# A change to a kernel

A Trainium2 kernel in Tile. Each change is traced through the code before it is run; then its result is given, and at the end why.

## The inputs

From the reference program:

~~~python
D_MODEL = 1024
BATCH = 1
SEQ = 256
DEPTH = 2
DEC_BATCH = 1
DEC_SEQ = 512
PAST_LEN = 128
HEAD_DIM = 64
N_HEADS = D_MODEL // HEAD_DIM
N_HEADS_NA = N_HEADS // 4
N_HEADS_DIL = N_HEADS - N_HEADS_NA
D_NA = N_HEADS_NA * HEAD_DIM
D_DIL = N_HEADS_DIL * HEAD_DIM
GRID_W = 64
NA_ROWS = 8
NA_COLS = 16
NA_Q_COLS = 16
NA_K_COLS = NA_Q_COLS + NA_COLS
DIL_PATTERNS = ((128, 1), (512, 4), (2048, 16))
DIL_BLOCK = 64
N_EXPERTS = 16
EXPERT_FF = D_MODEL
CAPACITY_FACTOR = 2
RMS_EPS = 1e-6
kernel_name = 'hybrid_na_dilated_ec_encoder'
_drawn_inputs = setup_inputs
def setup_inputs(seed: int = 0) -> dict:
    key = jax.random.key(seed)
    ks = jax.random.split(key, 14)
    f32 = jnp.float32
    nrm = jax.random.normal
    return {
        'x_prompt': nrm(ks[0], (BATCH, SEQ, D_MODEL), f32),
        'x_sample': nrm(ks[1], (DEC_BATCH, DEC_SEQ, D_MODEL), f32),
        'norm1': 1.0 + 0.01 * nrm(ks[2], (DEPTH, D_MODEL), f32),
        'w_in': nrm(ks[3], (DEPTH, D_MODEL, 3 * D_MODEL), f32) * D_MODEL ** -0.5,
        'rpb': 0.1 * nrm(ks[4], (DEPTH, N_HEADS_NA, 2 * NA_ROWS - 1, 2 * NA_COLS - 1), f32),
        'gain_na': 1.0 + 0.01 * nrm(ks[5], (DEPTH, D_NA), f32),
        'gain_dil': 1.0 + 0.01 * nrm(ks[6], (DEPTH, D_DIL), f32),
        'w_out': nrm(ks[7], (DEPTH, D_MODEL, D_MODEL), f32) * D_MODEL ** -0.5,
        'norm2': 1.0 + 0.01 * nrm(ks[8], (DEPTH, D_MODEL), f32),
        'w_router': nrm(ks[9], (DEPTH, D_MODEL, N_EXPERTS), f32) * D_MODEL ** -0.5,
        'w_gate': nrm(ks[10], (DEPTH, N_EXPERTS, D_MODEL, EXPERT_FF), f32) * D_MODEL ** -0.5,
        'w_up': nrm(ks[11], (DEPTH, N_EXPERTS, D_MODEL, EXPERT_FF), f32) * D_MODEL ** -0.5,
        'w_down': nrm(ks[12], (DEPTH, N_EXPERTS, EXPERT_FF, D_MODEL), f32) * EXPERT_FF ** -0.5,
        'final_norm': 1.0 + 0.01 * nrm(ks[13], (D_MODEL,), f32),
    }
def setup_inputs(seed=0):
    import zlib
    import numpy as np
    out = dict(_drawn_inputs(seed))
    spreads = {}
    factors = {'norm1': 2.983, 'gain_na': 6.731, 'gain_dil': 5.375, 'norm2': 5.581, 'final_norm': 5.495}
    for name, (base, spread) in spreads.items():
        noise = np.random.default_rng([zlib.crc32(name.encode()), seed]).standard_normal(out[name].shape)
        drawn = base * np.exp(spread * noise) if base else spread * noise
        out[name] = __import__('jax').numpy.asarray(drawn.astype(out[name].dtype))
    for name, factor in factors.items():
        out[name] = (out[name] * factor).astype(out[name].dtype)
    return out
~~~

## The kernel

This version passes the check below. Parts that the changes do not touch are left out, as marked.

~~~python
from contextlib import ExitStack
import numpy as np
import concourse.bass as bass
import concourse.tile as tile
from concourse import mybir
F32 = mybir.dt.float32
F32R = mybir.dt.float32r
U32 = mybir.dt.uint32
AF = mybir.ActivationFunctionType
OP = mybir.AluOpType
AX = mybir.AxisListType
D = 1024
KT = D // 128
DEPTH = 2
HEADS = 16
DH = 64
NA_HEADS = 4
EXPERTS = 16
FF = 1024
EPS = 1e-6
SP, SS = 256, 512
NTOK = SS + SP
# ... lines 23 to 28 stand in the diff
class Stream:
# ... lines 30 to 36 stand in the diff
        first = len(self.raw)
        self.raw += [(g, i) for i in range(parts)]
        return first
    def prefetch(self, n):
        while self.loaded < min(n, len(self.load)):
            pool, src, parts, _ = self.load[self.loaded]
            t = pool.tile([128, parts * 2048], F32, name="raw")
# ... lines 44 to 63 stand in the diff
def drain(*gens):
    for g in gens:
        for _ in g:
            pass
def weave(main, side, share):
    due = 0.0
    for c in main:
        due += c * share
        while due > 0:
            d = next(side, None)
            if d is None:
                due = float("-inf")
            else:
                due -= d
        yield c
    yield from side
class Kernel:
    def __init__(self, ctx, tc, a):
        self.ctx, self.tc, self.nc, self.a = ctx, tc, tc.nc, a
        nc = self.nc
        self.const = ctx.enter_context(tc.tile_pool(name="const", bufs=1))
        self.dram = ctx.enter_context(tc.tile_pool(name="dram", bufs=1, space=bass.MemoryType.DRAM))
        self.hilo = ctx.enter_context(tc.tile_pool(name="hilo", bufs=3))
        ctx.enter_context(tc.manual_schedule())
        self.ident = self.const.tile([128, 128], F32, name="ident")
        nc.scalar.dma_start(self.ident, a["ident"])
        self.half = self.const.tile([128, 16], F32, name="half")
        nc.gpsimd.memset(self.half, -0.5)
        self.gcol = self.const.tile([128, DEPTH, KT], F32, name="gcol")
        nc.gpsimd.dma_start(self.gcol, a["gains"])
        self.wr = self.const.tile([128, DEPTH, KT, EXPERTS], F32, name="wr")
        nc.gpsimd.dma_start(self.wr, a["w_router"])
        self.xres = self.dram.tile([NTOK, D], F32, name="xres")
        self.table = self.dram.tile([NTOK, D], F32, name="table")
        self.ws = Stream(nc, self.hilo)
    def psum(self, tag, shape=(128, 512)):
        return self.pp.tile(list(shape), F32, name=tag, bufs=1 if tag in ("av", "o") else 2)
    def x_rows(self, l, tr, t):
        if l == 0:
            return self.a["x_sample" if tr == 0 else "x_prompt"][t * 128:(t + 1) * 128]
        r = tr * SS + t * 128
        return self.xres[r:r + 128]
    def rstd(self, pool, ss, n, scale):
        nc = self.nc
        v = pool.tile([128, n], F32, name="var")
        nc.vector.tensor_scalar(v, ss, scale, EPS, op0=OP.mult, op1=OP.add)
        r = pool.tile([128, n], F32, name="rstd")
        nc.gpsimd.tensor_tensor(r, v, self.half[:, :n], op=OP.pow)
        return r
    def bcast(self, pool, row, name):
        t = pool.tile([128, D], F32, name=name)
        self.nc.gpsimd.dma_start(t, bass.AP(tensor=row.tensor, offset=row.offset, ap=[[0, 128], [1, D]]))
        return t
    def norm_tile(self, pool, x, g, out):
        nc = self.nc
        ss = pool.tile([128, 1], F32, name="ss")
        nc.scalar.activation(out, x, AF.Square, accum_out=ss)
        r = self.rstd(pool, ss, 1, 1.0 / D)
# ... lines 122 to 128 stand in the diff
            x = pool.tile([128, D], F32, name="x", bufs=2)
            nc.scalar.dma_start(x, self.x_rows(l, tr, t))
            h = pool.tile([128, D], F32, name="xn", bufs=T)
            self.norm_tile(pool, x, g, h)
            xn.append(h)
            yield 0.1
        for k in range(KT):
# ... lines 136 to 142 stand in the diff
    def project(self, first, T, pool, hT, qk, vs):
# ... lines 144 to 150 stand in the diff
                out = [pool.tile([128, S], F32R, name=f"qk{j}", bufs=2) for j in range(4)]
                for a in range(2):
                    p = self.psum("pj")[:, :S]
                    for k in range(KT):
# ... lines 155 to 182 stand in the diff
        for k in range(KT):
# ... lines 184 to 335 stand in the diff
        for t in range(T):
            h = pool.tile([128, D], F32, name="h2", bufs=2)
            self.norm_tile(pool, xo[:, t, :], g, h)
            r = tr * SS + t * 128
            nc.gpsimd.dma_start(self.table[r:r + 128], h)
            yield 0.1
            for b in range(2):
                p = self.psum("tp")
                for k in range(4):
                    nc.tensor.transpose(p[:, k * 128:(k + 1) * 128], h[:, (4 * b + k) * 128:(4 * b + k + 1) * 128],
                                        self.ident)
                dst = hT[:, 4 * b:4 * b + 4, t * 128:(t + 1) * 128]
                src = p.rearrange("p (k c) -> p k c", k=4)
                if b:
                    nc.scalar.activation(dst, src, AF.Copy)
                else:
                    nc.vector.tensor_copy(dst, src)
                yield 0.45
        lg = self.psum("o", (128, T, EXPERTS))
        for t in range(T):
            for k in range(KT):
                nc.tensor.matmul(lg[:, t, :], hT[:, k, t * 128:(t + 1) * 128], self.wr[:, l, k, :],
                                 start=k == 0, stop=k == KT - 1)
            yield 1.7
        mx = pool.tile([128, T], F32, name="rmx")
        nc.vector.tensor_reduce(mx, lg, axis=AX.X, op=OP.max)
        e = pool.tile([128, T, EXPERTS], F32, name="re")
        nc.vector.tensor_tensor(e, lg, mx[:, :, None].to_broadcast([128, T, EXPERTS]), op=OP.subtract)
        nc.scalar.activation(e, e, AF.Exp)
        sm = pool.tile([128, T], F32, name="rsm")
        nc.vector.tensor_reduce(sm, e, axis=AX.X, op=OP.add)
        nc.vector.reciprocal(sm, sm)
        nc.vector.tensor_mul(e, e, sm[:, :, None].to_broadcast([128, T, EXPERTS]))
        yield 1.0
        p = self.psum("tp")
        for t in range(T):
            nc.tensor.transpose(p[:EXPERTS, t * 128:(t + 1) * 128], e[:, t, :], self.ident)
        aff = pool.tile([EXPERTS, S], F32, name="aff")
        nc.vector.tensor_copy(aff, p[:EXPERTS, :S])
        yield 0.5
        gv, iv = route
        c0, n = (0, CAP_S) if tr == 0 else (CAP_S, CAP_P)
        ix = pool.tile([EXPERTS, n], U32, name="ix")
        for i in range(n // 8):
            v = gv[:, c0 + 8 * i:c0 + 8 * i + 8]
            nc.vector.max(v, aff)
            nc.vector.max_index(ix[:, 8 * i:8 * i + 8], v, aff)
            nc.vector.match_replace(aff, v, aff, -1.0)
            yield 0.1
        nc.vector.tensor_scalar(iv[:, c0:c0 + n], ix, float(tr * SS), None, op0=OP.add)
        yield 0.1
    def experts(self, l, first, pool, gT, iT):
        nc = self.nc
        xT, sil, hT = {}, {}, {}
        def gather(e):
            x = pool.tile([CAP, D], F32, name="xe", bufs=2)
            nc.gpsimd.indirect_dma_start(out=x, out_offset=None, in_=self.table,
                                         in_offset=bass.IndirectOffsetOnAxis(ap=iT[:, e:e + 1], axis=0))
            return x
        def flip(x, name):
            hi = pool.tile([128, KT, CAP], F32R, name=name + "h", bufs=2 if name == "x" else 1)
            lo = pool.tile([128, KT, CAP], F32R, name=name + "l", bufs=2 if name == "x" else 1)
            for b in range(2):
                p = self.pp.tile([128, 4, CAP], F32, name="tp", bufs=2)
                for k in range(4):
                    c = (4 * b + k) * 128
                    nc.tensor.transpose(p[:, k, :], x[:, c:c + 128], self.ident[:CAP, :CAP])
                s = slice(4 * b, 4 * b + 4)
                nc.scalar.activation(hi[:, s, :], p, AF.Copy)
                nc.vector.tensor_sub(lo[:, s, :], p, hi[:, s, :].bitcast(F32))
            return hi, lo
        def product(c, x, ps):
            for i in range(4):
                hi, lo = self.ws.get(c + i)
                for kk in range(2):
                    k = 2 * i + kk
                    for w, (y, a) in enumerate(((x[0], hi), (x[0], lo), (x[1], hi))):
                        for b in range(2):
                            o = kk * D + b * 512
                            nc.tensor.matmul(ps[b], y[:, k, :], a[:, o:o + 512], start=k == 0 and w == 0,
                                             stop=k == KT - 1 and w == 2)
                yield i
        def acc(tag):
            return [self.pp.tile([CAP, 512], F32, name=tag + str(b)) for b in range(2)]
        xe = {0: gather(0)}
        xT[0] = flip(xe.pop(0), "x")
        c = first
        ups = None
        for e in range(EXPERTS + 1):
            if e < EXPERTS:
                gp = acc("g")
                if e + 1 < EXPERTS:
                    xe[e + 1] = gather(e + 1)
                for i in product(c, xT[e], gp):
                    if i == 0 and e > 0:
                        hT[e - 1] = flip(hid, "h")
                c += 4
                sl = pool.tile([CAP, FF], F32, name="sil", bufs=1)
                for b in range(2):
                    nc.scalar.activation(sl[:, b * 512:(b + 1) * 512], gp[b], AF.Silu)
            else:
                hT[e - 1] = flip(hid, "h")
            if e > 0:
                dp = acc("d")
                for i in product(c, hT[e - 1], dp):
                    if i == 1 and e + 1 < EXPERTS:
                        xT[e + 1] = flip(xe.pop(e + 1), "x")
                c += 4
                y = pool.tile([CAP, D], F32, name="ye", bufs=2)
                for b in range(2):
                    nc.scalar.activation(y[:, b * 512:(b + 1) * 512], dp[b], AF.Copy, scale=gT[:, e - 1:e])
                nc.gpsimd.indirect_dma_start(
                    out=self.xres, out_offset=bass.IndirectOffsetOnAxis(ap=iT[:, e - 1:e], axis=0),
                    in_=y, in_offset=None, compute_op=OP.add)
            elif EXPERTS > 1:
                xT[1] = flip(xe.pop(1), "x")
            if e < EXPERTS:
                up = acc("u")
                for i in product(c, xT[e], up):
                    pass
                c += 4
                hid = pool.tile([CAP, FF], F32, name="hid", bufs=1)
                for b in range(2):
                    s = slice(b * 512, (b + 1) * 512)
                    nc.vector.tensor_mul(hid[:, s], up[b], sl[:, s])
    def layer(self, l):
        nc, tc, a = self.nc, self.tc, self.a
        with ExitStack() as lay:
            small = lay.enter_context(tc.tile_pool(name="route", bufs=1))
            gv = small.tile([EXPERTS, CAP], F32, name="gv")
            iv = small.tile([EXPERTS, CAP], F32, name="iv")
            gT = small.tile([CAP, EXPERTS], F32, name="gT")
            iT = small.tile([CAP, EXPERTS], U32, name="iT")
# ... lines 469 to 494 stand in the diff
                nc.vector.tensor_copy(gT, p[:CAP, 0:EXPERTS])
                nc.vector.tensor_copy(iT, p[:CAP, EXPERTS:2 * EXPERTS])
            with ExitStack() as ex:
                self.pp = ex.enter_context(tc.tile_pool(name="pe", bufs=1, space=bass.MemoryType.PSUM,
                                                        reuse_waits="tile"))
                raw = ex.enter_context(tc.tile_pool(name="rawe", bufs=3, reuse_waits="tile"))
                act = ex.enter_context(tc.tile_pool(name="act", bufs=1, reuse_waits="tile"))
                order = [("w_gate", 0), ("w_up", 0)]
                for e in range(1, EXPERTS):
                    order += [("w_gate", e), ("w_down", e - 1), ("w_up", e)]
                order.append(("w_down", EXPERTS - 1))
                f = [self.ws.add(raw, a[n][l, e], 4, 2) for n, e in order]
                self.ws.prefetch(len(self.ws.load) - len(order) + 3)
                self.ws.convert(f[0] + 2)
                self.experts(l, f[0], act, gT, iT)
    def final(self):
        nc, tc = self.nc, self.tc
        with tc.tile_pool(name="fin", bufs=2, reuse_waits="tile") as pool:
            g = self.bcast(pool, self.a["final_norm"], "gf")
            for t in range(NTOK // 128):
                x = pool.tile([128, D], F32, name="x", bufs=3)
                nc.sync.dma_start(x, self.xres[t * 128:(t + 1) * 128])
                h = pool.tile([128, D], F32, name="xn", bufs=3)
                self.norm_tile(pool, x, g, h)
                o = self.a["y_sample"][t * 128:(t + 1) * 128] if t < SS // 128 else \
                    self.a["y_prompt"][t * 128 - SS:(t + 1) * 128 - SS]
                nc.scalar.dma_start(o, h)
def build(tc, aps):
    with ExitStack() as ctx:
        k = Kernel(ctx, tc, aps)
        for l in range(DEPTH):
            k.layer(l)
        k.final()
def alibi_slopes(n):
    import math
    def pow2(m):
        start = 2.0 ** (-8.0 / m)
        return [start ** (i + 1) for i in range(m)]
    if math.log2(n).is_integer():
        s = pow2(n)
    else:
        c = 2 ** int(math.floor(math.log2(n)))
        s = pow2(c) + pow2(2 * c)[0::2][:n - c]
    return np.asarray(s, dtype=np.float32)
def dilated_table():
    d = np.abs(np.arange(128)[:, None] - np.arange(TW)[None, :] + (SS - 128))
    c = (d <= 64).astype(np.int32) + ((d % 4 == 0) & (d <= 256)) + ((d % 16 == 0) & (d <= 1024))
    log = np.where(c > 0, np.log(np.maximum(c, 1)), 0.0).astype(np.float32)
    s = alibi_slopes(HEADS - NA_HEADS)
    b = -s[:, None, None] * d.astype(np.float32)[None] + log[None]
    return np.where(c[None] > 0, b, np.float32(BIG)).astype(np.float32)
def na_table(rpb):
    p, j = np.arange(128)[:, None], np.arange(TW)[None, :] - (SS - 128)
    ro = j // 64 - p // 64
    qc, kc = p % 64, j % 64
    w0 = np.clip(qc - 8, 0, 48)
    ok = (kc >= w0) & (kc < w0 + 16)
    t = rpb[:, :, np.clip(ro + 7, 0, 14), np.clip(kc - qc + 15, 0, 30)]
    out = np.full(t.shape, BIG, np.float32)
    out[:, :, ok] = t[:, :, ok]
    return out
def layout(i):
    A = {k: np.asarray(v) for k, v in i.items()}
    w = A["w_in"].reshape(DEPTH, KT, 128, 3 * D)
    units = np.empty((DEPTH, len(UNITS), 128, 2048), np.float32)
    for n, (kind, u) in enumerate(UNITS):
        if kind == "v":
            b = w[:, :, :, 2 * D + 256 * u:2 * D + 256 * (u + 1)].transpose(0, 2, 1, 3)
        else:
            b = np.stack([w[:, :, :, a * D + 128 * u:a * D + 128 * (u + 1)] for a in range(2)], 1)
            b = b.transpose(0, 3, 1, 2, 4)
        units[:, n] = b.reshape(DEPTH, 128, 2048)
    wo = A["w_out"].reshape(DEPTH, KT, 128, 4, 256).transpose(0, 3, 2, 1, 4).reshape(DEPTH, 4, 128, 2048)
    out = {
        "x_sample": A["x_sample"].reshape(SS, D), "x_prompt": A["x_prompt"].reshape(SP, D),
        "w_in": units, "w_out": wo,
        "tab_na": na_table(A["rpb"]), "tab_dil": dilated_table(),
        "ident": np.eye(128, dtype=np.float32),
        "norm1": A["norm1"], "norm2": A["norm2"], "final_norm": A["final_norm"].reshape(1, D),
        "gains": np.concatenate([A["gain_na"], A["gain_dil"]], 1).reshape(DEPTH, KT, 128).transpose(2, 0, 1),
        "w_router": A["w_router"].reshape(DEPTH, KT, 128, EXPERTS).transpose(2, 0, 1, 3),
    }
    for n in ("w_gate", "w_up", "w_down"):
        out[n] = A[n].reshape(DEPTH, EXPERTS, KT, 128, D).transpose(0, 1, 3, 2, 4).reshape(
            DEPTH, EXPERTS, 128, KT * D)
    return {k: np.ascontiguousarray(v) for k, v in out.items()}
def kernel(**inputs):
    import concourse.bacc as bacc
    from concourse.bass_utils import run_bass_kernel_spmd
# ... lines 584 to 586 left out
    for n, v in arrays.items():
        aps[n] = nc.dram_tensor(f"in_{n}", v.shape, mybir.dt.from_np(v.dtype), kind="ExternalInput").ap()
    aps["y_prompt"] = nc.dram_tensor("y_prompt", (SP, D), F32, kind="ExternalOutput").ap()
    aps["y_sample"] = nc.dram_tensor("y_sample", (SS, D), F32, kind="ExternalOutput").ap()
# ... lines 591 to 594 left out
    return y["y_prompt"].reshape(1, SP, D), y["y_sample"].reshape(1, SS, D)
~~~

## The check

Each version is built for the chip and then run in the instruction-level simulator with its race detector on. The run must end, and the outputs must be finite and agree with the reference within bounds. A version can fail by a data race, a semaphore race, a deadlock, NaN or inf, wrong values, a read of memory that it has not written, or a refusal by the build. The simulator fills memory that was never written with NaN and refuses most reads of bytes that still belong to an earlier tile. Tile gives a tile its slot at its first write; tiles of one tag take their slots in the order in which the code first writes them, while other ready work may be reordered; a deadlock over slots is found when the kernel is built. The race detector takes semaphore waits and drains, with what follows from them, as order. Queue order serves between TensorE's matmuls and transposes, except in the row-tile case below; on another engine it does not order a compute instruction's write after an earlier compute instruction's read, whatever the distance. It also counts as data races, when nothing orders them, two engines on one PSUM bank and 32-partition quadrant, reads included; two matmuls from different row tiles of one tiling mode into one bank and quadrant; and two Pool instructions in which different Q7 cores both read or both write the same 16 partitions, the cores being counted from each operand's start partition. A wait on an engine's compute instruction covers its earlier compute instructions. Most reads of SBUF or PSUM bytes last written under another tensor's name are refused, padding included.

## Change 1, to the kernel above

~~~diff
--- before.py
+++ after.py
@@ -23,6 +23,7 @@
 CAP_S, CAP_P = 2 * SS // EXPERTS, 2 * SP // EXPERTS
 CAP = CAP_S + CAP_P
 TW = 2 * SS - 128
+TILES = (SS // 128, SP // 128)
 BIG = -1.0e30
 UNITS = [("v", 0), ("qk", 0), ("qk", 1), ("v", 1), ("qk", 2), ("qk", 3),
          ("v", 2), ("qk", 4), ("qk", 5), ("v", 3), ("qk", 6), ("qk", 7)]
@@ -30,7 +31,7 @@
     def __init__(self, nc, hilo):
         self.nc, self.hilo = nc, hilo
         self.raw, self.parts, self.load = [], {}, []
-        self.loaded = self.split = 0
+        self.loaded = self.split = self.at = 0
     def add(self, pool, src, parts, ahead):
         g = len(self.load)
         self.load.append((pool, src, parts, ahead))
@@ -44,20 +45,28 @@
             self.nc.sync.dma_start(t, src)
             self.load[self.loaded] = (t,) + self.load[self.loaded][1:]
             self.loaded += 1
-    def convert(self, n):
-        nc = self.nc
-        while self.split < min(n, len(self.raw)):
-            g, i = self.raw[self.split]
+    def piece(self, cut):
+        nc = self.nc
+        if self.split >= len(self.raw):
+            return
+        g, i = self.raw[self.split]
+        if self.at == 0:
             self.prefetch(g + 1)
-            w = self.load[g][0][:, i * 2048:(i + 1) * 2048]
-            hi = self.hilo.tile([128, 2048], F32R, name="hi")
-            lo = self.hilo.tile([128, 2048], F32R, name="lo")
-            nc.scalar.activation(hi, w, AF.Copy)
-            nc.vector.tensor_sub(lo, w, hi.bitcast(F32))
-            self.parts[self.split] = (hi, lo)
+            self.parts[self.split] = [self.hilo.tile([128, 2048], F32R, name=n) for n in ("hi", "lo")]
+        n = 2048 // cut
+        hi, lo = (t[:, self.at:self.at + n] for t in self.parts[self.split])
+        w = self.load[g][0][:, i * 2048 + self.at:i * 2048 + self.at + n]
+        nc.scalar.activation(hi, w, AF.Copy)
+        nc.vector.tensor_sub(lo, w, hi.bitcast(F32))
+        self.at += n
+        if self.at == 2048:
+            self.at = 0
             self.split += 1
             if i == self.load[g][2] - 1:
                 self.prefetch(g + 1 + self.load[g][3])
+    def convert(self, n, cut=1):
+        while self.split < min(n, len(self.raw)):
+            self.piece(cut if self.at == 0 else 2048 // (2048 - self.at))
     def get(self, i, ahead=2):
         self.convert(i + 1 + ahead)
         return self.parts.pop(i)
@@ -122,7 +131,8 @@
         nc.vector.scalar_tensor_tensor(out, x, r, g, op0=OP.mult, op1=OP.mult)
     def norm1(self, l, tr, pool, hT):
         nc = self.nc
-        T = (SS if tr == 0 else SP) // 128
+        T = TILES[tr]
+        S = T * 128
         g = self.bcast(pool, self.a["norm1"][l:l + 1], "g1")
         xn = []
         for t in range(T):
@@ -136,7 +146,6 @@
             p = self.psum("tp")
             for t in range(T):
                 nc.tensor.transpose(p[:, t * 128:(t + 1) * 128], xn[t][:, k * 128:(k + 1) * 128], self.ident)
-            S = T * 128
             nc.scalar.activation(hT[0][:, k, :], p[:, :S], AF.Copy)
             nc.vector.tensor_sub(hT[1][:, k, :], p[:, :S], hT[0][:, k, :].bitcast(F32))
             yield 0.11 * T
@@ -144,7 +153,8 @@
         nc = self.nc
         S = T * 128
         for n, (kind, i) in enumerate(UNITS):
-            hi, lo = self.ws.get(first + n)
+            hi, lo = self.ws.get(first + n, 1 if n < len(UNITS) - 1 else 0)
+            self.units = n
             if kind == "qk":
                 hi = hi.rearrange("p (a k c) -> p a k c", a=2, k=KT)
                 lo = lo.rearrange("p (a k c) -> p a k c", a=2, k=KT)
@@ -155,28 +165,36 @@
                         nc.tensor.matmul(p, hi[:, a, k, :], hT[0][:, k, :], start=k == 0, stop=False)
                         nc.tensor.matmul(p, hi[:, a, k, :], hT[1][:, k, :], start=False, stop=False)
                         nc.tensor.matmul(p, lo[:, a, k, :], hT[0][:, k, :], start=False, stop=k == KT - 1)
-                        if k == 3:
-                            yield 0.25
+                        if k == 1:
+                            self.ws.piece(2)
+                        self.units += 1 / 16
+                        if k < KT - 1:
+                            yield 0.16 * T
                     h, r = out[2 * a], out[2 * a + 1]
                     s = DH ** -0.5 if a == 0 else 1.0
                     nc.scalar.activation(h, p, AF.Copy, scale=s)
                     nc.vector.scalar_tensor_tensor(r, p, s, h.bitcast(F32), op0=OP.mult, op1=OP.subtract)
                     if a == 1:
                         qk[i] = out
-                    yield 0.25
+                    yield 0.16 * T
             else:
                 hi = hi.rearrange("p (k c) -> p k c", k=KT)
                 lo = lo.rearrange("p (k c) -> p k c", k=KT)
                 v = pool.tile([128, T, 4, 2, DH], F32R, name="v", bufs=2)
                 for t in range(T):
                     p = self.psum("pj")[:, :256]
-                    self.x_stationary(p, hT, t, hi, lo)
+                    for k in self.x_stationary(p, hT, t, hi, lo):
+                        self.units += 1 / (8 * T)
+                        if k == 3 and t % (T // 2) == 0:
+                            self.ws.piece(2)
+                        if k < KT - 1:
+                            yield 0.32
                     pv = p.rearrange("p (h d) -> p h d", h=4)
                     nc.scalar.activation(v[:, t, :, 0, :], pv, AF.Copy)
                     nc.vector.tensor_sub(v[:, t, :, 1, :], pv, v[:, t, :, 0, :].bitcast(F32))
                     if t == T - 1:
                         vs[i] = v
-                    yield 1.0 / T
+                    yield 0.32
     def x_stationary(self, p, hT, t, hi, lo):
         nc = self.nc
         s = slice(t * 128, (t + 1) * 128)
@@ -184,152 +202,175 @@
             nc.tensor.matmul(p, hT[0][:, k, s], hi[:, k, :], start=k == 0, stop=False)
             nc.tensor.matmul(p, hT[0][:, k, s], lo[:, k, :], start=False, stop=False)
             nc.tensor.matmul(p, hT[1][:, k, s], hi[:, k, :], start=False, stop=k == KT - 1)
-    def scores(self, l, h, T, pool, qk):
-        nc = self.nc
+            yield k
+    def mixer(self, l, tr, pool, hT, oT, first):
+        nc = self.nc
+        T = TILES[tr]
         S = T * 128
-        tab = pool.tile([128, TW], F32, name="tab", bufs=2)
-        nc.gpsimd.dma_start(tab, self.a["tab_na"][l, h] if h < NA_HEADS else self.a["tab_dil"][h - NA_HEADS])
-        qh, ql, kh, kl = qk[h // 2]
-        r = slice((h % 2) * DH, (h % 2 + 1) * DH)
-        den = pool.tile([128, T], F32, name="den", bufs=4)
-        P = []
-        for t in range(T):
-            p = self.psum("s")[:, :S]
-            s = slice(t * 128, (t + 1) * 128)
-            nc.tensor.matmul(p, qh[r, s], kh[r], start=True, stop=False)
-            nc.tensor.matmul(p, qh[r, s], kl[r], start=False, stop=False)
-            nc.tensor.matmul(p, ql[r, s], kh[r], start=False, stop=True)
-            o = SS - 128 - 128 * t
-            m = pool.tile([128, 1], F32, name="m", bufs=4)
-            nc.vector.tensor_tensor_reduce(out=p, in0=p, in1=tab[:, o:o + S], scale=-1.0, scalar=3.0e38,
-                                           op0=OP.add, op1=OP.min, accum_out=m)
-            e = pool.tile([128, S], F32, name="e", bufs=2 * T)
-            nc.scalar.activation(e, p, AF.Exp, bias=m, scale=-1.0, accum_out=den[:, t:t + 1])
-            P.append(e)
-        return P, den
-    def flip(self, P, T, pool):
-        nc = self.nc
-        S = T * 128
-        out = []
-        for j in range(T):
-            p = self.psum("tp")[:, :S]
-            for t in range(T):
-                nc.tensor.transpose(p[:, t * 128:(t + 1) * 128], P[t][:, j * 128:(j + 1) * 128], self.ident)
-            h = pool.tile([128, S], F32R, name="ph", bufs=min(T, 3))
-            r = pool.tile([128, S], F32R, name="pl", bufs=min(T, 3))
-            nc.scalar.activation(h, p, AF.Copy)
-            nc.vector.tensor_sub(r, p, h.bitcast(F32))
-            out.append((h, r))
-            yield out
-    def mixer(self, l, tr, pool, hT, oT, first):
-        nc = self.nc
-        T = (SS if tr == 0 else SP) // 128
-        S = T * 128
+        G = 512 // S
         qk, vs = {}, {}
         pj = self.project(first, T, pool, hT, qk, vs)
-        cost = 11.0 * T / 4
-        state = {"done": 0.0, "due": 2.0}
-        def fill():
-            while state["done"] < min(state["due"], len(UNITS)) - 1e-6:
-                c = next(pj)
-                state["done"] += c
-                yield c * cost
-        st, uT, on = {}, {}, {}
-        for h in range(HEADS + 4):
-            if h < HEADS:
-                state["due"] = max(state["due"], UNITS.index(("qk", h // 2)) + 1)
-                yield from fill()
-                st[h] = self.scores(l, h, T, pool, qk)
-                yield 0.65 * T
-            state["due"] += 0.28
-            yield from fill()
-            j = h - 1
-            if 0 <= j < HEADS:
-                state["due"] = max(state["due"], UNITS.index(("v", j // 4)) + 1)
-                yield from fill()
-                P, den = st[j]
-                v = vs[j // 4]
-                av = self.psum("av")[:, :S]
-                gen = self.flip(P, T, pool)
-                pend = next(gen)
-                for c in range(T):
-                    if c + 1 < T:
-                        next(gen)
-                    elif True:
-                        state["due"] += 0.25
-                        yield from fill()
-                    ph, pl = pend[c]
-                    w = v[:, c, j % 4, :, :].rearrange("p a d -> p (a d)")
-                    nc.tensor.matmul(av, w, ph, start=c == 0, stop=False)
-                    nc.tensor.matmul(av, w, pl, start=False, stop=c == T - 1)
-                if j % 2 == 0:
-                    uT[j // 2] = pool.tile([128, S], F32, name="uT", bufs=2)
-                t = pool.tile([64, S], F32, name="ut", bufs=1)
-                nc.scalar.activation(t, av[64:128], AF.Copy)
-                nc.vector.tensor_add(uT[j // 2][(j % 2) * DH:(j % 2 + 1) * DH], av[0:64], t)
-                yield 0.9 * T
-            state["due"] += 0.28
-            yield from fill()
-            j = h - 2
-            if j >= 1 and j % 2 == 1 and j < HEADS:
-                i = j // 2
-                p = self.psum("o")[:, :S]
+        self.units = 0
+        groups = HEADS // G
+        tabs, den, e, flip, av, uT, on = {}, {}, {}, {}, {}, {}, {}
+        def need(kind, i):
+            u = UNITS.index((kind, i))
+            while (i not in qk) if kind == "qk" else (i not in vs):
+                yield next(pj)
+        def table(g):
+            if g >= groups:
+                return
+            for h in range(g * G, g * G + G):
+                tabs[h] = pool.tile([128, TW], F32, name="tab", bufs=2 * G)
+                nc.gpsimd.dma_start(tabs[h], self.a["tab_na"][l, h] if h < NA_HEADS
+                                    else self.a["tab_dil"][h - NA_HEADS])
+        def scores(g, t):
+            if t == 0:
+                den[g] = pool.tile([128, T, G], F32, name="den", bufs=4)
+            p = self.psum("s").rearrange("p (g s) -> p g s", g=G)
+            x = pool.tile([128, G, S], F32, name="e", bufs=2 * T)
+            e[g, t] = x
+            s = slice(t * 128, (t + 1) * 128)
+            for j in range(G):
+                h = g * G + j
+                qh, ql, kh, kl = qk[h // 2]
+                r = slice((h % 2) * DH, (h % 2 + 1) * DH)
+                nc.tensor.matmul(p[:, j], qh[r, s], kh[r], start=True, stop=False)
+                nc.tensor.matmul(p[:, j], qh[r, s], kl[r], start=False, stop=False)
+                nc.tensor.matmul(p[:, j], ql[r, s], kh[r], start=False, stop=True)
+            o = SS - 128 - 128 * t
+            for j in range(G):
+                m = pool.tile([128, 1], F32, name="m", bufs=8)
+                nc.vector.tensor_tensor_reduce(out=p[:, j], in0=p[:, j], in1=tabs[g * G + j][:, o:o + S],
+                                               scale=-1.0, scalar=3.0e38, op0=OP.add, op1=OP.min, accum_out=m)
+                nc.scalar.activation(x[:, j], p[:, j], AF.Exp, bias=m, scale=-1.0,
+                                     accum_out=den[g][:, t, j:j + 1])
+        def turn(g, j):
+            p = self.psum("tp")
+            for a in range(G):
                 for t in range(T):
-                    nc.tensor.transpose(p[:, t * 128:(t + 1) * 128], uT[i][:, t * 128:(t + 1) * 128], self.ident)
-                sq = pool.tile([128, S], F32, name="sq", bufs=1)
-                nc.scalar.activation(sq, p, AF.Square)
-                ss = pool.tile([128, T, 2], F32, name="oss")
-                nc.vector.tensor_reduce(ss.rearrange("p t a -> p (t a)"), sq.rearrange("p (g d) -> p g d", d=DH),
-                                        axis=AX.X, op=OP.add)
-                d2 = pool.tile([128, T, 2], F32, name="od2")
+                    nc.tensor.transpose(p[:, a * S + t * 128:a * S + (t + 1) * 128],
+                                        e[g, t][:, a, j * 128:(j + 1) * 128], self.ident)
+            hi = pool.tile([128, G, S], F32R, name="ph", bufs=3)
+            lo = pool.tile([128, G, S], F32R, name="pl", bufs=3)
+            nc.scalar.activation(hi.rearrange("p g s -> p (g s)"), p, AF.Copy)
+            nc.vector.tensor_sub(lo.rearrange("p g s -> p (g s)"), p, hi.rearrange("p g s -> p (g s)").bitcast(F32))
+            flip[g, j] = hi, lo
+        def values(g, j):
+            if j == 0:
+                av[g] = self.psum("av").rearrange("p (g s) -> p g s", g=G)
+            hi, lo = flip.pop((g, j))
+            for a in range(G):
+                h = g * G + a
+                w = vs[h // 4][:, j, h % 4, :, :].rearrange("p a d -> p (a d)")
+                nc.tensor.matmul(av[g][:, a], w, hi[:, a], start=j == 0, stop=False, skip_group_check=True)
+                nc.tensor.matmul(av[g][:, a], w, lo[:, a], start=False, stop=j == T - 1, skip_group_check=True)
+            if j == T - 1:
+                ut = pool.tile([64, G, S], F32, name="ut", bufs=1)
+                nc.scalar.activation(ut, av[g][64:128], AF.Copy)
+                for a in range(G):
+                    h = g * G + a
+                    if h % 2 == 0:
+                        uT[h // 2] = pool.tile([128, S], F32, name="uT", bufs=2)
+                    nc.vector.tensor_add(uT[h // 2][(h % 2) * DH:(h % 2 + 1) * DH], av[g][0:64, a], ut[:, a])
+        def norm(i):
+            p = self.psum("o")[:, :S]
+            for t in range(T):
+                nc.tensor.transpose(p[:, t * 128:(t + 1) * 128], uT[i][:, t * 128:(t + 1) * 128], self.ident)
+            sq = pool.tile([128, S], F32, name="sq", bufs=1)
+            nc.scalar.activation(sq, p, AF.Square)
+            ss = pool.tile([128, 2 * T], F32, name="oss")
+            nc.vector.tensor_reduce(ss, sq.rearrange("p (g d) -> p g d", d=DH), axis=AX.X, op=OP.add)
+            d2 = pool.tile([128, T, 2], F32, name="od2")
+            if G == 2:
+                nc.vector.scalar_tensor_tensor(d2, den[i], EPS, den[i], op0=OP.mult, op1=OP.mult)
+            else:
                 for a in range(2):
-                    dn = st[2 * i + a][1]
+                    dn = den[2 * i + a][:, :, 0]
                     nc.vector.scalar_tensor_tensor(d2[:, :, a], dn, EPS, dn, op0=OP.mult, op1=OP.mult)
-                va = pool.tile([128, T, 2], F32, name="ova")
-                nc.vector.scalar_tensor_tensor(va, ss, 1.0 / DH, d2, op0=OP.mult, op1=OP.add)
-                r = pool.tile([128, T, 2], F32, name="or")
-                nc.gpsimd.tensor_tensor(r.rearrange("p t a -> p (t a)"), va.rearrange("p t a -> p (t a)"),
-                                        self.half[:, :2 * T], op=OP.pow)
-                o = pool.tile([128, S], F32, name="on", bufs=1)
-                nc.vector.tensor_mul(o.rearrange("p (g d) -> p g d", d=DH), p.rearrange("p (g d) -> p g d", d=DH),
-                                     r.rearrange("p t a -> p (t a)")[:, :, None].to_broadcast([128, 2 * T, DH]))
-                on[i] = o
-                yield 0.11 * T
-            j = h - 3
-            if j >= 1 and j % 2 == 1 and j < HEADS:
-                i = j // 2
-                p = self.psum("o")[:, :S]
-                o = on.pop(i)
-                for t in range(T):
-                    nc.tensor.transpose(p[:, t * 128:(t + 1) * 128], o[:, t * 128:(t + 1) * 128], self.ident)
-                nc.scalar.activation(oT[:, i, :], p, AF.Copy, scale=self.gcol[:, l, i:i + 1])
-                yield 0.11 * T
-        drain(pj)
-    def out_proj(self, l, tr, pool, oT, oS, first, xo):
-        nc = self.nc
-        T = (SS if tr == 0 else SP) // 128
-        for k in range(KT):
-            nc.scalar.activation(oS[0][:, k, :], oT[:, k, :], AF.Copy)
-            nc.vector.tensor_sub(oS[1][:, k, :], oT[:, k, :], oS[0][:, k, :].bitcast(F32))
+            d2 = d2.rearrange("p t a -> p (t a)")
+            va = pool.tile([128, 2 * T], F32, name="ova")
+            nc.vector.scalar_tensor_tensor(va, ss, 1.0 / DH, d2, op0=OP.mult, op1=OP.add)
+            r = pool.tile([128, 2 * T], F32, name="or")
+            nc.gpsimd.tensor_tensor(r, va, self.half[:, :2 * T], op=OP.pow)
+            on[i] = pool.tile([128, S], F32, name="on", bufs=1)
+            nc.vector.tensor_mul(on[i].rearrange("p (g d) -> p g d", d=DH), p.rearrange("p (g d) -> p g d", d=DH),
+                                 r[:, :, None].to_broadcast([128, 2 * T, DH]))
+        def back(i):
+            p = self.psum("o")[:, :S]
+            o = on.pop(i)
+            for t in range(T):
+                nc.tensor.transpose(p[:, t * 128:(t + 1) * 128], o[:, t * 128:(t + 1) * 128], self.ident)
+            nc.scalar.activation(oT[:, i, :], p, AF.Copy, scale=self.gcol[:, l, i:i + 1])
+        def fill(x):
+            while self.units < min(2.35 + 0.75 * x, len(UNITS) - 0.01):
+                c = next(pj, None)
+                if c is None:
+                    break
+                yield c
+        table(0)
+        for g in range(groups + 3):
+            x = g * G
+            atoms = []
+            if g < groups:
+                yield from need("qk", x // 2)
+                table(g + 1)
+                S_ = [(lambda t=t: scores(g, t), 0.64) for t in range(T)]
+            else:
+                S_ = [None] * T
+            f = g - 1
+            if 0 <= f < groups:
+                yield from need("v", f * G // 4)
+                X_ = [(lambda j=j: turn(f, j), 0.43) for j in range(T)]
+                A_ = [(lambda j=j: values(f, j), 0.43) for j in range(T)]
+            else:
+                X_ = A_ = [None] * T
+            N_ = []
+            if G == 2:
+                if 0 <= g - 2 < groups:
+                    N_ = [(lambda: norm(g - 2), 0.22)]
+                B_ = [(lambda: back(g - 3), 0.22)] if 0 <= g - 3 < groups else []
+            else:
+                N_ = [(lambda: norm((g - 2) // 2), 0.43)] if g % 2 == 1 and 0 <= g - 2 < groups else []
+                B_ = [(lambda: back((g - 3) // 2), 0.43)] if g % 2 == 0 and 0 <= g - 3 < groups else []
+            if T == 4:
+                atoms = [S_[0], X_[0], *N_, S_[1], X_[1], A_[0], S_[2], X_[2], A_[1], S_[3], X_[3], A_[2],
+                         *B_, A_[3]]
+            else:
+                atoms = [S_[0], *B_, X_[0], *N_, S_[1], X_[1], A_[0], A_[1]]
+            atoms = [a for a in atoms if a]
+            for n, (fn, c) in enumerate(atoms):
+                fn()
+                yield c
+                yield from fill(x + G * (n + 1) / len(atoms))
+        yield from pj
+    def out_proj(self, l, tr, oT, oS, first, xo):
+        nc = self.nc
+        T = TILES[tr]
         for t in range(T):
             nc.scalar.dma_start(xo[:, t, :], self.x_rows(l, tr, t))
-        yield 0.1
+        for t in range(T):
+            s = slice(t * 128, (t + 1) * 128)
+            nc.scalar.activation(oS[0][:, :, s], oT[:, :, s], AF.Copy)
+            nc.vector.tensor_sub(oS[1][:, :, s], oT[:, :, s], oS[0][:, :, s].bitcast(F32))
         for n in range(4):
             hi, lo = self.ws.get(first + n, min(2, 3 - n))
             hi = hi.rearrange("p (k c) -> p k c", k=KT)
             lo = lo.rearrange("p (k c) -> p k c", k=KT)
             for t in range(T):
                 p = self.psum("pj")[:, :256]
-                self.x_stationary(p, oS, t, hi, lo)
+                for k in self.x_stationary(p, oS, t, hi, lo):
+                    if k < KT - 1:
+                        yield 0.32
                 s = xo[:, t, n * 256:(n + 1) * 256]
                 nc.vector.tensor_add(s, s, p)
                 if n == 3:
                     r = tr * SS + t * 128
                     nc.gpsimd.dma_start(self.xres[r:r + 128], xo[:, t, :])
-                yield 2.6
+                yield 0.32
     def router(self, l, tr, pool, xo, route):
         nc = self.nc
-        T = (SS if tr == 0 else SP) // 128
+        T = TILES[tr]
         S = T * 128
         g = self.bcast(pool, self.a["norm2"][l:l + 1], "g2")
         hT = pool.tile([128, KT, S], F32, name="h2T")
@@ -469,26 +510,42 @@
             with ExitStack() as mx:
                 self.pp = mx.enter_context(tc.tile_pool(name="ps", bufs=2, space=bass.MemoryType.PSUM,
                                                         reuse_waits="tile"))
-                for tr in range(2):
-                    T = (SS if tr == 0 else SP) // 128
-                    S = T * 128
-                    with ExitStack() as st:
-                        big = st.enter_context(tc.tile_pool(name="big", bufs=1, reuse_waits="tile"))
-                        raw = st.enter_context(tc.tile_pool(name="rawm", bufs=2, reuse_waits="tile"))
-                        fu = [self.ws.add(raw, a["w_in"][l, i], 1, 1) for i in range(len(UNITS))]
-                        fo = [self.ws.add(raw, a["w_out"][l, i], 1, 1) for i in range(4)]
-                        self.ws.prefetch(len(self.ws.load) - 14)
-                        hT = [big.tile([128, KT, S], F32R, name=f"hT{i}") for i in range(2)]
-                        with tc.tile_pool(name="nrm", bufs=1, reuse_waits="tile") as np_:
-                            drain(self.norm1(l, tr, np_, hT))
-                        oT = big.tile([128, KT, S], F32, name="oT")
-                        with tc.tile_pool(name="att", bufs=2, reuse_waits="tile") as att:
-                            drain(self.mixer(l, tr, att, hT, oT, fu[0]))
-                        oS = [big.tile([128, KT, S], F32R, name=f"hT{i}") for i in range(2)]
-                        with tc.tile_pool(name="rt", bufs=1, reuse_waits="tile") as rt:
-                            xo = rt.tile([128, T, D], F32, name="xo")
-                            drain(self.out_proj(l, tr, rt, oT, oS, fo[0], xo))
-                            drain(self.router(l, tr, rt, xo, (gv, iv)))
+                raw = mx.enter_context(tc.tile_pool(name="rawm", bufs=2, reuse_waits="tile"))
+                add = lambda n, k: [self.ws.add(raw, a[n][l, i], 1, 1) for i in range(k)][0]
+                f = [(add("w_in", len(UNITS)), add("w_out", 4)) for _ in range(2)]
+                self.ws.prefetch(len(self.ws.load) - 30)
+                def pool(name, st, bufs=1, side="left"):
+                    return st.enter_context(tc.tile_pool(name=name, bufs=bufs, reuse_waits="tile", side=side))
+                def split_pair(p, S, name):
+                    return [p.tile([128, KT, S], F32R, name=f"{name}{i}") for i in range(2)]
+                st0, st1, str_ = (mx.enter_context(ExitStack()) for _ in range(3))
+                big0 = pool("big0", st0)
+                hT = split_pair(big0, SS, "hT")
+                with ExitStack() as s:
+                    drain(self.norm1(l, 0, pool("nrm0", s), hT))
+                oT = big0.tile([128, KT, SS], F32, name="oT")
+                with ExitStack() as s:
+                    drain(self.mixer(l, 0, pool("att0", s, 2), hT, oT, f[0][0]))
+                oS = split_pair(big0, SS, "hT")
+                big1 = pool("big1", st1, side="right")
+                hT1 = split_pair(big1, SP, "hT")
+                rt0 = pool("rt0", str_, side="right")
+                xo = rt0.tile([128, TILES[0], D], F32, name="xo")
+                with ExitStack() as s:
+                    side = self.norm1(l, 1, pool("nrm1", s), hT1)
+                    drain(weave(self.out_proj(l, 0, oT, oS, f[0][1], xo), side, 0.15))
+                st0.close()
+                oT1 = big1.tile([128, KT, SP], F32, name="oT")
+                with ExitStack() as s:
+                    side = self.router(l, 0, rt0, xo, (gv, iv))
+                    drain(weave(self.mixer(l, 1, pool("att1", s, 2), hT1, oT1, f[1][0]), side, 0.35))
+                str_.close()
+                oS1 = split_pair(big1, SP, "hT")
+                with ExitStack() as s:
+                    rt1 = pool("rt1", s)
+                    xo = rt1.tile([128, TILES[1], D], F32, name="xo")
+                    drain(self.out_proj(l, 1, oT1, oS1, f[1][1], xo))
+                    drain(self.router(l, 1, rt1, xo, (gv, iv)))
                 p = self.psum("tp")
                 nc.tensor.transpose(p[:CAP, 0:EXPERTS], gv, self.ident[:EXPERTS, :EXPERTS])
                 nc.tensor.transpose(p[:CAP, EXPERTS:2 * EXPERTS], iv, self.ident[:EXPERTS, :EXPERTS])
~~~

### Trace

1. Hunks in order.
 - `TILES` constant; `Stream.at`.
 - `convert` becomes `piece(cut)`, touching tags `hi`/`lo` (3 slots each) and `raw`.
 - `norm1`: `T` and `S` moved only.
 - `project`: `get` with ahead 1 or 0, `self.units`, pieces inside the k loops, more yields.
 - `x_stationary` becomes a generator.
 - `mixer`: rewritten with `G = 512 // S` heads per group; tags `s`, `tp`, `av`, `o`, `tab`, `e`, `ph`, `pl`, `ut`, `uT`, `den`, `on`.
 - `out_proj`: split per token tile.
 - `layer`: one `rawm`, pools on two sides, `weave` of norm1 with out_proj and of router with mixer.

2. Weight slots. `get(first+0, 1)` converts parts 0 and 1. Unit 0 runs two `piece(2)` calls, which convert part 2. In unit 1, part 3 takes the slot of part 0, whose matmuls were already emitted. At unit 11 the pieces finish part 13, leaving 11, 12 and 13 live. `get(12, 2)` then writes part 14 over part 11, after `yield from pj`. A half-done part gives `2048 // (2048 - 1024)` = 2, so `n` = 1024 and the part closes exactly. `hi.bitcast(F32)` reads only the slice just written. Raw loads start with `len - 30`, which is 2 of 32, for 2 slots; `prefetch(g + 2)` comes after part g is read. Nothing wrong here.

3. Does the router's `lg` (tag `o`, one slot) collide with `norm(0)` in the weave? `lg` is first written after side cost 4.0. It is last read by the subtract, after side cost 4.0 + 4 × 1.7 = 10.8, so at main cost 10.8 / 0.35 = 30.9. For the prompt a unit costs 16 × 0.32 = 5.12. Before `norm(0)` at g = 2 the fill bound is 2.35 + 0.75 × 4.57 = 5.78 units, about 29.8. The atoms add 1.28 + 3.0 + 1.07, giving 35.1. The subtract is emitted first, with about 4 to spare. The router's `tp` tiles are filled and emptied between yields, so they do not straddle one.

4. Does `v` (2 slots) lock at G = 2? `v` 2 is first evacuated at units 6.5. After `A_[0]` of g = 2 the bound is 2.35 + 0.75 × 5.714 = 6.64, so that evacuation precedes `values(1, 1)`, the last reader of `v` 0. ScalarE waits there. TensorE goes on with k = 0 to 2 of the next token tile in the other `pj` slot, then with `values(1, 1)`. Its `ph`/`pl` were written by `turn(1, 1)` earlier on both engines. `v` 0 is then freed. No cycle appears with engines advancing separately; how strictly the builder treats this order is not printed. A smaller risk remains.
 For `qk`, pair 2 is first written at unit 4.5, x = 2.87, after g = 0 (x < 2). Pair 3 comes at x = 4.2, after g = 1. Both fit.

5. Space, in the phase where out_proj 0 runs with norm1 1: const 1664, hilo 49152, route about 896, rawm 16384, big0 49152, nrm1 about 20576, big1 24576, rt0 about 47744 (xo 16384, g2 4096, h2T 16384, h2 8192, aff 2048, the rest small). The sum is about 210144 bytes against about 212992. It fits, narrowly.

6. Scores, sample stream: S = 512, G = 1. Each `p` holds one head in its own bank, the next tile has the other slot, and reuse waits for the readers. Row groups alternate by head, but never inside one tile.

7. Scores, prompt stream: S = 256, G = 2. `p = self.psum("s").rearrange("p (g s) -> p g s", g=G)` is one 2 KiB bank with two halves. At g = 0, t = 0:
 - j = 0, h = 0: `r` = 0:64. Three matmuls with `qh[r, s]`, `kh[r]`, contraction 64 rows from partition 0, into columns 0–255, partitions 0–127.
 - j = 1, h = 1: `r` = 64:128. Three matmuls from partition 64 into columns 256–511, the same partitions.
 Does anything order the third matmul of j = 0 before the first of j = 1? The Trainium skill's TensorE page says the row tile follows from where `lhsT`/`rhs` start in SBUF, and that matmuls in distinct row groups run concurrently. These are therefore two row tiles of one mode. The PSUM page says two such writes into one bank and quadrant collide, disjoint columns included, with software responsible for ordering them. Tile gives a TensorE pair queue order only; between row tiles that does not serve. Between the two j trips stand no evacuation and no wait: the DVE loop `for j in range(G)` starts only after all six matmuls. Operands for both heads come from the same `qk[0]` tiles, so j = 1 meets no new wait either. All four quadrants of the bank are shared. This is a data race, met in every prompt group: at g = 0, at a middle g = 4 (heads 8 and 9) and at g = 7 (heads 14 and 15).

8. `values` at G = 2: `av[g][:, a]` puts both heads in one bank with `start=j == 0` for each. For j = 0, a = 0 writes columns 0–255; then a = 1 starts and clears the written-bits of the whole bank. For j = 1, a = 0 has `start=False` and finds clear bits, so it overwrites. The even head loses its first 128 keys. `skip_group_check=True` silences the group check. The prompt outputs would be wrong, though finite. The contraction here is 128 rows for both, so there is no row-tile conflict in this place.

9. Remaining places.
 - `turn` transposes with 128 rows into one bank, so no row tiles differ.
 - DVE and ScalarE alternating on the two halves of `p` are different engines on one bank, which Tile serialises.
 - `norm`/`back`: at g = 3 and G = 2, `back(0)` precedes `norm(1)`, so one `on` slot suffices; at G = 1, norm comes on odd g and back on even g, the last at g = 18.
 - `uT`: two slots hold pairs g - 1 and g - 2.
 - `den[i]` is [128, T, 2], matching `d2`.
 - `oS` takes the `hT` slots after the last project matmul.

10. Weighing. Two faults are certain: the row-tile race in `scores` and the cleared bits in `values`. The race stands earlier in the code, at the first prompt group of layer 0, and the detector sees it while running; the wrong sums would show only in the final comparison. The `v` slot order of step 4 is a possible build-time deadlock but closes on per-engine order. The forecast is a data race on PSUM between matmuls of different row tiles.

Verdict before the run: it fails with a data race (chance of passing: 3 in 100).

### Result

The version failed with a data race.

~~~text
PsumBankConflict: PSUM bank conflict (core 0): PE WRITE(s_3501) and the earlier PE WRITE(s_3501) both use PSUM bank 4, partitions 0-31, and nothing orders them: the earlier instruction is PE instruction #1971 and engine PE is only synchronized with PE instructions through #1964. PSUM collision: two Tensor Engine matmuls from different row tiles (stationary operands at SBUF partitions 0 and 64, tiling mode 64x128) write the same PSUM bank quadrant (partitions 0-127 and 0-127) without ordering. The PE array runs different row tiles of one tiling mode concurrently; on trn2 this is NRT error 1004 (PSUM_COLLISION) at 4 or more fp32 columns per matmul and silently wrong sums at 1-2 columns.
Prior Instruction I-3505 :  PE Matmult out=[dt.float32@s_3501_set:[[512, 128], [1, 256]]] in=[dt.float32r@qk2_3390_set:[[256, 64], [1, 256]], dt.float32r@qk1_3389_set:[[256, 64], [1, 128]]] start_tensor_calc=False stop_tensor_calc=True tile_size=(64, 128) tile_position=(0, 0) 
Current Instruction I-3506 :  PE Matmult out=[dt.float32@s_3501_set+256:[[512, 128], [1, 256]]] in=[dt.float32r@qk2_3390_set+16384:[[256, 64], [1, 256]], dt.float32r@qk0_3388_set+16384:[[256, 64], [1, 128]]] start_tensor_calc=True stop_tensor_calc=False tile_size=(64, 128) tile_position=(64, 0) 
~~~

## Trying a fix

Step 7 found it: I-3505 is head 0's third matmul at position (0, 0), I-3506 head 1's first at (64, 0), both into `s_3501`, bank 4. PE is synchronized only through #1964, before #1971. Each head needs its own bank. Step 8's cleared bits in `values` are mended too.

~~~diff
--- before.py
+++ after.py
@@ -228,5 +228,5 @@
             if t == 0:
                 den[g] = pool.tile([128, T, G], F32, name="den", bufs=4)
-            p = self.psum("s").rearrange("p (g s) -> p g s", g=G)
+            p = [self.psum("s")[:, :S] for _ in range(G)]
             x = pool.tile([128, G, S], F32, name="e", bufs=2 * T)
             e[g, t] = x
@@ -236,13 +236,13 @@
                 qh, ql, kh, kl = qk[h // 2]
                 r = slice((h % 2) * DH, (h % 2 + 1) * DH)
-                nc.tensor.matmul(p[:, j], qh[r, s], kh[r], start=True, stop=False)
-                nc.tensor.matmul(p[:, j], qh[r, s], kl[r], start=False, stop=False)
-                nc.tensor.matmul(p[:, j], ql[r, s], kh[r], start=False, stop=True)
+                nc.tensor.matmul(p[j], qh[r, s], kh[r], start=True, stop=False)
+                nc.tensor.matmul(p[j], qh[r, s], kl[r], start=False, stop=False)
+                nc.tensor.matmul(p[j], ql[r, s], kh[r], start=False, stop=True)
             o = SS - 128 - 128 * t
             for j in range(G):
                 m = pool.tile([128, 1], F32, name="m", bufs=8)
-                nc.vector.tensor_tensor_reduce(out=p[:, j], in0=p[:, j], in1=tabs[g * G + j][:, o:o + S],
+                nc.vector.tensor_tensor_reduce(out=p[j], in0=p[j], in1=tabs[g * G + j][:, o:o + S],
                                                scale=-1.0, scalar=3.0e38, op0=OP.add, op1=OP.min, accum_out=m)
-                nc.scalar.activation(x[:, j], p[:, j], AF.Exp, bias=m, scale=-1.0,
+                nc.scalar.activation(x[:, j], p[j], AF.Exp, bias=m, scale=-1.0,
                                      accum_out=den[g][:, t, j:j + 1])
         def turn(g, j):
@@ -264,5 +264,5 @@
                 h = g * G + a
                 w = vs[h // 4][:, j, h % 4, :, :].rearrange("p a d -> p (a d)")
-                nc.tensor.matmul(av[g][:, a], w, hi[:, a], start=j == 0, stop=False, skip_group_check=True)
+                nc.tensor.matmul(av[g][:, a], w, hi[:, a], start=j == 0 and a == 0, stop=False, skip_group_check=True)
                 nc.tensor.matmul(av[g][:, a], w, lo[:, a], start=False, stop=j == T - 1, skip_group_check=True)
             if j == T - 1:
~~~

The two `s` slots now hold one head each, and the next token tile waits for the `Exp` reads, so no bank meets two row tiles unordered. The bank count stays 8. In `values` one start clears the whole bank; the second head's first matmul finds clear bits and overwrites, then both accumulate. The waits on `s` come sooner, but their readers are emitted earlier and need no later matmul. An unseen fault in the woven router remains the main risk. Chance of passing: 84 in 100.

The patched version passed the check.

The run confirms that the program with both mends builds and agrees with the reference; it was not run on a chip. The patch cures the race. It gives up two heads in one `s` bank, and with it part of the overlap of one prompt token tile's score matmuls with the previous tile's reads: the next tile's first head now waits for the reads of the previous tile's first head, but not for those of its second head. No run tested the `values` hunk alone. "Each head needs its own bank" is stricter than the rule: two heads may share a bank where a wait orders the writes of the one row tile before those of the other.

## Why change 1 failed

The rule stands in the message, in the check and on the Trainium skill's PSUM page: two row tiles of one tiling mode may not write one bank and quadrant unordered, even in disjoint columns. In the earlier passing kernel each head and token tile took its own `self.psum("s")`, so no bank held both row groups without a slot wait between them. A chip would be harmed too: page and message give error 1004 at 4 or more columns, and here there are 256.

The trace in hindsight. Step 7 decided it, down to the pair: third matmul of `j = 0`, first of `j = 1`.

Step 9 has one false phrase: "two slots hold pairs g - 1 and g - 2" holds only for `G == 2`. At `G == 1`, g = 3, `values(2, ...)` writes `uT[1]` and `norm(0)` reads `uT[0]`. Two slots still suffice.

The recounts of steps 3, 4 and 5 hold: 30.9 against 35.1, 6.64, and about 210144 bytes.

Step 8's second fault is real by the PSUM page, though the failing run stopped before it could show and no run had it alone. The patched version lacks it, through `start=j == 0 and a == 0`.

Step 4 left the builder's order open. The failing version was built and ran to the race, and the patched version keeps that `v` order and passed, so no deadlock arises there.

To carry over. When a change packs several heads into one PSUM bank, work out the start partition of each matmul's 64-row operands: starts at 0 and 64 are different row tiles, and queue order on TensorE does not order their writes to a shared bank and quadrant. Check as well which `start` clears the bank's written-bits while another group in it is still open.
